# A change to a kernel

A Trainium2 kernel in Tile for eight cores. Each change is traced through the code before it is run; then its result is given, and at the end why.

## The inputs

From the reference program:

~~~python
D_MODEL = 1024
BATCH = 1
SEQ = 1024
DEPTH = 1
N_MIXERS = 3
MEM_LEN = 256
EPS = 1e-6
A_HEADS = 4
A_DQK = D_MODEL // 8
A_DV = D_MODEL // A_HEADS
A_CHUNK = 64
A_CONV = 4
A_IN = 2 * A_HEADS * A_DQK + 2 * A_HEADS * A_DV + 2 * A_HEADS
B_HEADS = 4
B_DK = D_MODEL // 8
B_DV = D_MODEL // B_HEADS
B_RANK = 16
B_TAU = 16.0
B_CHUNK = 32
B_IN = 2 * B_HEADS * B_DK + 2 * B_HEADS * B_DV + B_RANK
C_GROUP = 16
C_GROUPS = D_MODEL // C_GROUP
C_STATE = 64
DT_MIN = 1e-3
DT_MAX = 1e-1
X_HEADS = 4
X_DH = D_MODEL // X_HEADS
D_FF = ((8 * D_MODEL + 3 * 256 - 1) // (3 * 256)) * 256
kernel_name = 'hybrid_mlstm_gla_s5_xattn_swiglu'
F32 = jnp.float32
~~~

The reference program's inputs, by name, type and shape, before any split over the cores:

~~~text
x: bfloat16 [1, 1024, 1024]
mem: bfloat16 [1, 256, 1024]
norm_mix: bfloat16 [1, 1024]
norm_x: bfloat16 [1, 1024]
norm_ffn: bfloat16 [1, 1024]
norm_mem: bfloat16 [1024]
norm_final: bfloat16 [1024]
a_w_in: bfloat16 [1, 1024, 3080]
a_conv_w: bfloat16 [1, 4, 1024]
a_gate_b: bfloat16 [1, 8]
a_norm: bfloat16 [1, 1024]
a_w_out: bfloat16 [1, 1024, 1024]
b_w_in: bfloat16 [0, 1024, 3088]
b_gate_w2: bfloat16 [0, 16, 512]
b_gate_b: bfloat16 [0, 512]
b_norm: bfloat16 [0, 1024]
b_w_out: bfloat16 [0, 1024, 1024]
c_w_in: bfloat16 [0, 1024, 1024]
c_lam_re: bfloat16 [0, 64, 64]
c_lam_im: bfloat16 [0, 64, 64]
c_log_dt: bfloat16 [0, 64]
c_b_re: bfloat16 [0, 64, 64, 16]
c_b_im: bfloat16 [0, 64, 64, 16]
c_c_re: bfloat16 [0, 64, 16, 64]
c_c_im: bfloat16 [0, 64, 16, 64]
c_d: bfloat16 [0, 1024]
c_w_gate: bfloat16 [0, 1024, 1024]
c_b_gate: bfloat16 [0, 1024]
c_w_out: bfloat16 [0, 1024, 1024]
x_w_q: bfloat16 [1, 1024, 1024]
x_w_kv: bfloat16 [1, 1024, 2048]
x_w_o: bfloat16 [1, 1024, 1024]
f_w_gate: bfloat16 [1, 1024, 2816]
f_w_up: bfloat16 [1, 1024, 2816]
f_w_down: bfloat16 [1, 2816, 1024]
~~~

## The kernel

This version passes the check below. Parts that the changes do not touch are left out, as marked.

~~~python
import concourse.bass as bass
from concourse import mybir
from concourse.libnrt import PhysicalAddress, get_dma_mask_from_physical, logical_to_physical_core_id
from concourse.masks import make_identity
BF = mybir.dt.bfloat16
F32 = mybir.dt.float32
F16 = mybir.dt.float16
ACT = mybir.ActivationFunctionType
ALU = mybir.AluOpType
ENG = mybir.EngineType
# ... lines 11 to 17 stand in the diff
        "mem": (None, "hbm", None),
# ... lines 19 to 47 stand in the diff
    with ExitStack() as es:
        _body(tc, ins, outs, es)
def _body(tc, ins, outs, es):
    nc = tc.nc
    v, s, g, pe, sp = nc.vector, nc.scalar, nc.gpsimd, nc.tensor, nc.sync
    pid = nc.partition_id()
    head = pid // 2
    half = pid % 2
    x = ins["x"]
    w_in = ins["a_w_in"][0]
    con = es.enter_context(tc.sbuf_pool(name="con", bufs=1))
    ar = es.enter_context(tc.sbuf_pool(name="ar", bufs=1))
    ps = es.enter_context(tc.psum_pool(name="ps", bufs=4))
    es.enter_context(tc.manual_schedule(engines={ENG.PE, ENG.Activation, ENG.DVE, ENG.SP, ENG.Pool}))
    KB = 1024
    def A(kb, shape, dt, name):
        return ar.tile(shape, dt, name=name, offset=int(round(kb * KB)))
    def mm(shape, name, dt=F32):
        return ps.tile(shape, dt, name=name, tag="mm", bufs=4)
    def tr(shape, name, dt=F16):
        return ps.tile(shape, dt, name=name, tag="tr", bufs=2)
    def one(shape, name, tag, dt=F32):
        return ps.tile(shape, dt, name=name, tag=tag, bufs=1)
    def dep(inst, on):
        tc.add_manual_dep(inst.ins, on.ins.name, mybir.DependencyInfo(mybir.DependencyClass.Sync, mybir.DependencyReason.DATA))
    chain = []
    def load(out, in_, after=None, window=3):
        i = sp.dma_start(out=out, in_=in_)
        if window and len(chain) >= window:
            dep(i, chain[-window])
        if after is not None:
            dep(i, after)
        chain.append(i)
        return i
    xt = [A(2 * c, [128, 1024], BF, f"x{c}") for c in range(4)]
    wqk = A(8, [128, 8, 256], BF, "wqk")
    wk = A(12, [128, 8, 256], BF, "wk")
    wq = A(16, [128, 8, 256], BF, "wq")
    wqT = A(20, [128, 2, 1024], BF, "wqT")
    memt = A(24, [128, 1024], BF, "memt")
    memT = A(26, [128, 8, 128], F16, "memT")
    wv = A(28, [128, 8, 256], BF, "wv")
    wo = A(32, [128, 2, 1024], BF, "wo")
    wvo = A(36, [128, 8, 512], BF, "wvo")
    z = A(44, [128, 2, 520], F16, "z")
    kT = A(46.5, [128, 2, 128], F16, "kT")
    vT = A(47, [128, 2, 128], BF, "vT")
    xT = A(48, [128, 8, 516], F16, "xT")
    xhn = A(56.5, [3, 1024], F16, "xhn")
    mub = A(60, [128, 512], F32, "mub")
    mb = A(62, [128, 512], F32, "mb")
    mbm = A(64, [128, 4, 128], F32, "mbm")
    qd = A(66, [128, 512], F32, "qd")
    dd = [A(o, [128, 512 - 128 * i], F32, f"d{i}") for i, o in enumerate((68, 70, 120, 121))]
    qkT = A(72, [128, 2, 512], F16, "qkT")
    sg = A(74, [128, 4, 256], F32, "sg")
    vx = A(78, [128, 4, 258], F16, "vx")
    pts = [A(80.25 + 1 * c, [128, 512 - 128 * c], F16, f"p{c}") for c in range(3)] + [A(83.25, [128, 128], F16, "p3")]
    str_ = A(84, [128, 8, 264], F16, "str")
    kw = A(88.25, [128, 4, 128], F16, "kw")
    hs = A(89.25, [128, 8, 2, 64], F16, "hs")
    qb = A(91.25, [128, 512], F16, "qb")
    yb = [A(92.25 + 0.5 * i, [128, 256], F16, f"y{i}") for i in range(4)]
    st = A(94.25, [128, 264], F16, "st")
    c0 = A(94.8125, [128, 264], F16, "c0")
# ... lines 113 to 128 stand in the diff
    hb1 = A(L + 40, [128, 1024], F16, "hb1")
# ... lines 130 to 147 stand in the diff
    for i in range(2):
        s.dma_start(out=vecA[8 + 4 * i:12 + 4 * i, :], in_=ins["a_conv_w"][0][:, bass.ds(head * 128 + 512 * i, 128)])
    wg8 = con.tile([128, 8, 8], BF, name="wg8")
    for c in range(4):
        load(xt[c][:], x[0, bass.ds(half * 512 + c * 128, 128), :], window=0)
    load(xh[:], x[0, bass.ds(half * 509, 3), :], window=0)
    load(wg8[:], kp(w_in[:, 3072:3080]), window=0)
    load(wqk[:, :, 128:256], kp(w_in[:, bass.ds(512 + head * 128, 128)]), window=0)
    load(wqk[:, :, 0:128], kp(w_in[:, bass.ds(head * 128, 128)]), window=0)
    load(wvo[:, :, 0:256], kp(w_in[:, bass.ds(1024 + head * 256, 256)]))
    load(memt[:], ins["mem"][0])
    load(wk[:], kp(ins["x_w_kv"][0][:, bass.ds(head * 256, 256)]))
    load(wq[:], kp(ins["x_w_q"][0]))
    load(wvo[:, :, 256:512], kp(w_in[:, bass.ds(2048 + head * 256, 256)]))
    load(wv[:], kp(ins["x_w_kv"][0][:, bass.ds(1024 + head * 256, 256)]))
    load(wo[:], kp(ins["x_w_o"][0]))
    idf = con.tile([128, 128], F32, name="idf")
    make_identity(nc, idf[:])
    ident = con.tile([128, 128], BF, name="ident")
    v.tensor_copy(ident[:], idf[:])
    idh = con.tile([128, 128], F16, name="idh")
    v.tensor_copy(idh[:], idf[:])
    ones = con.tile([128, 128], F32, name="ones")
    g.memset(ones[:], 1.0)
    tri = con.tile([128, 128], F32, name="tri")
    g.affine_select(out=tri[:], in_=ones[:], compare_op=ALU.is_ge, fill=0.0, base=0, pattern=[[1, 128]], channel_multiplier=-1)
    bigm = con.tile([128, 128], F32, name="bigm")
    g.memset(bigm[:], -BIG)
    g.affine_select(out=bigm[:], in_=bigm[:], compare_op=ALU.is_ge, fill=BIG, base=0,
                    pattern=[[1, 128]], channel_multiplier=-1)
    sel = con.tile([128, 4, 128], F32, name="sel")
    v.tensor_copy(sel[:], idf[:, 0:4].unsqueeze(2).broadcast_to([128, 4, 128]))
    rT = con.tile([128, 128], F32, name="rT")
    v.memset(rT[:], 0.0)
    Ml = con.tile([128, 128], F32, name="Ml")
    v.memset(Ml[:], 0.0)
    two = con.tile([128, 2], F32, name="two")
    g.memset(two[:, 0:1], 0.0)
    g.memset(two[:, 1:2], 1.0)
    epsc = con.tile([128, 1], F32, name="epsc")
    g.memset(epsc[:], EPS)
    hf = con.tile([128, 1], F32, name="hf")
    v.tensor_copy(hf[:], two[:, bass.ds(half, 1)])
    lfp = con.tile([128, 5], F32, name="lfp")
    g.memset(lfp[:, 0:1], 0.0)
    msg = con.tile([128, 4], F32, name="msg")
    g.memset(msg[:], 0.0)
    g.memset(vx[:, :, 256:258], 1.0)
    g.memset(st[:, 256:264], 0.0)
    gb = con.tile([128, 8], BF, name="gb")
    g.dma_start(out=gb[:], in_=ins["a_gate_b"][0:1, :].broadcast_to([128, 8]))
    vecB = con.tile([26, 128], BF, name="vecB")
    g.dma_start(out=vecB[0:8, :], in_=ins["norm_mem"].rearrange("(k p) -> k p", p=128))
    g.dma_start(out=vecB[8:16, :], in_=ins["norm_x"][0].rearrange("(k p) -> k p", p=128))
    g.dma_start(out=vecB[16:24, :], in_=ins["norm_ffn"][0].rearrange("(k p) -> k p", p=128))
    g.dma_start(out=vecB[24:26, :], in_=ins["a_norm"][0].rearrange("(k p) -> k p", p=128))
    s.preload_act_table_set("natural_log_exp_and_others")
    wz = con.tile([128, 512], BF, name="wz")
    v.memset(wz[:], 0.0)
    def warm_pe(n):
        p = mm([128, 512], "pwz")
        for _ in range(n):
            pe.matmul(p[:], wz[:, 0:128], wz[:], start=True, stop=True)
    def rstd(r, ss, n=1024.0):
        s.activation(r, ss, ACT.Ln, scale=1.0 / n, bias=epsc[0:r.shape[0], :])
        s.activation(r, r, ACT.Exp, scale=-0.5)
    def sumsq(eng, src, out, n=128):
        if eng == "s":
            s.activation(junks[0:n, 0:src.shape[-1]], src, ACT.Square, accum_out=out)
        else:
            v.scalar_tensor_tensor(out=junkv[0:n, 0:src.shape[-1]], in0=src, scalar=1.0, in1=src, op0=ALU.mult, op1=ALU.mult, accum_out=out)
    ssx = con.tile([128, 5], F32, name="ssx")
    rx = con.tile([128, 5], F32, name="rx")
    v.memset(ssx[:], 1.0)
    warm_pe(10)
    pga = tr([128, 16], "pga", BF)
    pe.transpose(pga[:], vecA[:], ident[0:16, 0:16])
    ga = con.tile([128, 16], F32, name="ga")
    v.tensor_copy(ga[:], pga[:])
    gmix = ga[:, 0:8]
    for m in range(8):
        g.tensor_scalar(out=dg[:, m, :], in0=ident[:], scalar1=ga[:, 8 + m:9 + m], scalar2=None, op0=ALU.mult)
# ... lines 230 to 232 left out
    for k in range(8):
        pt = (mm if k % 2 else tr)([128, 512], f"ptr{k}", BF)
        for c in range(4):
            pe.transpose(pt[:, c * 128:(c + 1) * 128], xt[c][:, k * 128:(k + 1) * 128], ident[:])
        if k in (1, 4, 6):
            s.activation(xT[:, k, 4:516], pt[:], ACT.Copy, scale=gmix[:, k:k + 1])
        else:
            v.tensor_scalar(out=xT[:, k, 4:516], in0=pt[:], scalar1=gmix[:, k:k + 1], scalar2=None, op0=ALU.mult)
    sumsq("s", xt[3][:], ssx[:, 3:4])
    sumsq("v", xh[:], ssx[0:3, 4:5], n=3)
    rstd(rx[:], ssx[:])
    pk = mm([128, 512], "pk")
    for k in range(8):
        pe.matmul(pk[:], wqk[:, k, 128:256], xT[:, k, 4:516], start=(k == 0), stop=(k == 7))
    pg = one([128, 4, 8], "pg", "b0")
# ... lines 248 to 250 left out
    prT = tr([4, 128], "prT", F32)
    pe.transpose(prT[:], rx[:, 0:4], idf[:])
    v.tensor_copy(rT[0:4, :], prT[:])
    v.tensor_scalar(out=xhn[:], in0=xh[:], scalar1=rx[0:3, 4:5], scalar2=None, op0=ALU.mult)
    gt = con.tile([128, 4, 8], F32, name="gt")
    v.tensor_tensor(out=gt[:], in0=pg[:], in1=rx[:, 0:4].unsqueeze(2).broadcast_to([128, 4, 8]), op=ALU.mult)
    v.tensor_tensor(out=gt[:], in0=gt[:], in1=gb[:].unsqueeze(1).broadcast_to([128, 4, 8]), op=ALU.add)
# ... lines 258 to 262 left out
    v.scalar_tensor_tensor(out=ng[:], in0=fg, scalar=-1.0, in1=fg, op0=ALU.mult, op1=ALU.min)
    v.tensor_copy(ig[:], gt[:, :, bass.ds(head, 1)])
    ig = ig[:, :, 0]
    s.activation(ng[:], ng[:], ACT.Exp)
    s.activation(ng[:], ng[:], ACT.Ln, bias=1.0)
    pq = mm([128, 512], "pq")
    def qproj(ks):
        for k in ks:
            pe.matmul(pq[:], wqk[:, k, 0:128], xT[:, k, 4:516], start=(k == 0), stop=(k == 7))
    qproj(range(0, 2))
    prb = mm([128, 512], "prb")
    for c in range(4):
        pe.matmul(prb[:, c * 128:(c + 1) * 128], sel[:, c, :], rT[:], start=True, stop=True)
    s.copy(rb[:], prb[:])
    pth = tr([128, 8, 4], "pth", F16)
    for k in range(8):
        pe.transpose(pth[:, k, 0:3], xhn[:, k * 128:(k + 1) * 128], idh[0:3, 0:3])
    v.tensor_tensor(out=xT[:, :, 1:4], in0=pth[:, :, 0:3], in1=gmix.unsqueeze(2).broadcast_to([128, 8, 3]), op=ALU.mult)
    lf = con.tile([128, 4], F32, name="lf")
    v.scalar_tensor_tensor(out=lf[:], in0=fg, scalar=0.0, in1=ng[:], op0=ALU.min, op1=ALU.subtract)
    v.tensor_tensor_scan(out=lfp[:, 1:5], data0=ones[:, 0:4], data1=lf[:], initial=0.0, op0=ALU.mult, op1=ALU.add)
    v.tensor_tensor(out=z[:, 1, 4:516], in0=pk[:], in1=rb[:], op=ALU.mult)
    rxh = con.tile([128, 4], F32, name="rxh")
    v.tensor_scalar(out=rxh[:], in0=rx[:, 0:4], scalar1=0.5, scalar2=None, op0=ALU.mult)
    qproj(range(2, 5))
    ph = one([128, 2, 4], "ph", "b1")
    for i in (1, 0):
        for k in range(8):
            pe.matmul(ph[:, i, 0:3], wqk[:, k, i * 128:(i + 1) * 128], xT[:, k, 1:4], start=(k == 0), stop=(k == 7))
    v.tensor_scalar(out=z[:, :, 1:4], in0=ph[:, :, 0:3], scalar1=hf[:], scalar2=None, op0=ALU.mult)
    pF = tr([128, 8], "pF", F32)
    pe.matmul(pF[:, 0:5], ones[:], lfp[:], start=True, stop=False)
    pe.matmul(pF[:, 0:4], tri[:], lf[:], start=False, stop=True)
    u = con.tile([128, 4], F32, name="u")
    v.tensor_tensor(out=u[:], in0=ig, in1=pF[:, 0:4], op=ALU.subtract)
    Fc = con.tile([128, 5], F32, name="Fc")
    v.tensor_copy(Fc[:], pF[:, 0:5])
    qproj(range(5, 8))
    ssm = con.tile([128, 1], F32, name="ssm")
    rm = con.tile([128, 1], F32, name="rm")
    sumsq("s", memt[:], ssm[:])
    rstd(rm[:], ssm[:])
    def conv_mm(i):
        p = mm([128, 512], f"pc{i}")
        for j in range(4):
            pe.matmul(p[:], dg[:, 4 * i + j, :], z[:, i, 1 + j:513 + j], start=(j == 0), stop=(j == 3))
        s.activation(ee[i][:], p[:], ACT.Tanh, scale=0.5)
        return p
    def conv_act(i, p):
        v.scalar_tensor_tensor(out=qkT[:, i, :], in0=ee[i][:], scalar=1.0, in1=p[:], op0=ALU.add, op1=ALU.mult)
    def vproj(c2):
        p = mm([128, 2, 256], f"pv{c2}")
        for c in (2 * c2, 2 * c2 + 1):
            for k in range(8):
                pe.matmul(p[:, c % 2, :], xT[:, k, 4 + c * 128:132 + c * 128], wvo[:, k, 0:256], start=(k == 0), stop=(k == 7))
        for c in (2 * c2, 2 * c2 + 1):
            s.activation(vx[:, c, 0:256], p[:, c % 2, :], ACT.Copy, scale=rx[:, c:c + 1])
    def oproj(c2, which):
        p = mm([128, 2, 256], f"po{c2}{which[0]}")
        for c in which:
            for k in range(8):
                pe.matmul(p[:, c, :], xT[:, k, 4 + (2 * c2 + c) * 128:132 + (2 * c2 + c) * 128], wvo[:, k, 256:512], start=(k == 0), stop=(k == 7))
        for c in which:
            s.activation(sg[:, 2 * c2 + c, :], p[:, c, :], ACT.Tanh, scale=rxh[:, 2 * c2 + c:2 * c2 + c + 1])
    pc1 = conv_mm(1)
    puT = tr([4, 128], "puT", F32)
    pe.transpose(puT[:], u[:], idf[:])
    v.tensor_tensor_scan(out=Ml[0:4, :], data0=ones[0:4, :], data1=puT[:], initial=-1e30, op0=ALU.mult, op1=ALU.max)
    v.tensor_tensor(out=z[:, 0, 4:516], in0=pq[:], in1=rb[:], op=ALU.mult)
    pgb = tr([128, 26], "pgb", BF)
    pe.transpose(pgb[:], vecB[:], ident[0:26, 0:26])
    conv_act(1, pc1)
    gn = con.tile([128, 26], F32, name="gn")
    v.tensor_copy(gn[:], pgb[:])
    gmem, gffn = gn[:, 0:8], gn[:, 16:24]
    pmb = one([128, 512], "pmb", "b0")
    for c in range(4):
        pe.matmul(pmb[:, c * 128:(c + 1) * 128], sel[:, c, :], Ml[:], start=True, stop=True)
    pmt = tr([128, 4], "pmt", F32)
    pe.transpose(pmt[:], Ml[0:4, :], idf[0:4, 0:4])
    vproj(0)
    v.tensor_copy(mub[:, 0:128], pmb[:, 0:128])
    for c in range(1, 4):
        v.tensor_scalar(out=mub[:, c * 128:(c + 1) * 128], in0=pmb[:, c * 128:(c + 1) * 128], scalar1=mub[:, c * 128 - 1:c * 128], scalar2=None, op0=ALU.max)
    nme = con.tile([128, 1], F32, name="nme")
    v.tensor_scalar(out=nme[:], in0=mub[:, 511:512], scalar1=0.0, scalar2=-1.0, op0=ALU.max, op1=ALU.mult)
    v.tensor_tensor(out=msg[:, 0:1], in0=Fc[:, 4:5], in1=nme[:], op=ALU.subtract)
    rec = con.tile([128, 8, 4], F32, name="rec")
    _broadcast(tc, rec, rec[:], msg[:], "R p f -> S p R f", "repeat")
    ws = con.tile([128, 4], F32, name="ws")
    s.activation(ws[:], u[:], ACT.Exp, bias=nme[:])
    muc = con.tile([128, 4], F32, name="muc")
    v.tensor_copy(muc[:, 0:1], pmt[:, 0:1])
    v.tensor_tensor(out=muc[:, 1:4], in0=pmt[:, 1:4], in1=mub[:].rearrange("p (c t) -> p c t", c=4)[:, 0:3, 127], op=ALU.max)
    ptk = tr([128, 512], "ptk", F16)
    for c in range(4):
        pe.transpose(ptk[:, c * 128:(c + 1) * 128], qkT[:, 1, c * 128:(c + 1) * 128], idh[:])
    for c in range(4):
        v.tensor_scalar(out=kw[:, c, :], in0=ptk[:, c * 128:(c + 1) * 128], scalar1=ws[:, c:c + 1], scalar2=None, op0=ALU.mult)
    vproj(1)
    SC = 0.25 * 128.0 ** -0.5
    pc0 = conv_mm(0)
    memn = memt[:].bitcast(F16)
    v.tensor_scalar(out=memn, in0=memt[:], scalar1=rm[:], scalar2=None, op0=ALU.mult)
    pst = one([128, 512], "pst", "b1")
    for c in range(4):
# ... lines 369 to 375 stand in the diff
        pw = tr([128, 1024], f"pw{e}", BF)
        for k in range(8):
            pe.transpose(pw[:, k * 128:(k + 1) * 128], wq[:, k, e * 128:(e + 1) * 128], ident[:])
        s.copy(wqT[:, e, :], pw[:])
    src = head * 2
    m0 = con.tile([128, 1], F32, name="m0")
    v.tensor_tensor(out=memT[:], in0=pmm[:], in1=gmem.unsqueeze(2).broadcast_to([128, 8, 128]), op=ALU.mult)
    conv_act(0, pc0)
    v.tensor_tensor(out=m0[:], in0=rec[:, bass.ds(src, 1), 0], in1=hf[:], op=ALU.mult)
    v.tensor_scalar(out=mb[:], in0=mub[:], scalar1=m0[:], scalar2=None, op0=ALU.max)
    enm = con.tile([128, 4], F32, name="enm")
    v.scalar_tensor_tensor(out=enm[:], in0=muc[:], scalar=m0[:], in1=Fc[:, 0:4], op0=ALU.max, op1=ALU.add)
    gxs = con.tile([128, 8], F32, name="gxs")
    v.tensor_scalar(out=gxs[:], in0=gn[:, 8:16], scalar1=1.0 / 16, scalar2=None, op0=ALU.mult)
    gan = con.tile([128, 2], F32, name="gan")
    v.tensor_scalar(out=gan[:], in0=gn[:, 24:26], scalar1=0.5, scalar2=None, op0=ALU.mult)
    def decay(c):
        n = 512 - c * 128
        if c < 3:
            s.activation(dd[c][:, 128:n], mb[:, (c + 1) * 128:512], ACT.Exp, scale=-1.0, bias=u[:, c:c + 1])
        s.activation(dd[c][:, 0:128], mbm[:, c, :], ACT.Exp, scale=-1.0, bias=u[:, c:c + 1])
# ... lines 397 to 441 stand in the diff
    for j in range(4):
        for c in range(j + 1):
            pe.matmul(pn[j][:, 0:257], pts[c][:, (j - c) * 128:(j - c + 1) * 128], vx[:, c, 0:257], start=(c == 0), stop=False)
        pe.matmul(pn[j][:, 0:257], qb[:, j * 128:(j + 1) * 128], c0[:, 0:257], start=False, stop=True)
        v.scalar_tensor_tensor(out=sg[:, j, :], in0=sg[:, j, :], scalar=1.0, in1=pn[j][:, 0:256], op0=ALU.add, op1=ALU.mult)
        v.tensor_copy(dn[:, j:j + 1], pn[j][:, 256:257])
        s.activation(junks[:, 0:256], pn[j][:, 0:256], ACT.Square, accum_out=ssh[:, j:j + 1])
    pvm = one([128, 2, 128], "pvm", "b0")
# ... lines 450 to 455 stand in the diff
    v.scalar_tensor_tensor(out=dn[:], in0=dn[:], scalar=256.0 * EPS, in1=dn[:], op0=ALU.mult, op1=ALU.mult)
    v.tensor_tensor(out=ssh[:], in0=ssh[:], in1=dn[:], op=ALU.add)
    v.tensor_copy(vT[:], pvm[:])
    ch = con.tile([128, 4], F32, name="ch")
    s.activation(ch[:], ssh[:], ACT.Ln, scale=1.0 / 256)
    s.activation(ch[:], ch[:], ACT.Exp, scale=-0.5)
    py = [tr([128, 512], f"py{k}", F16) for k in range(2)]
    for j in range(4):
        if j == 1:
            s.activation(yb[j][:], sg[:, j, :], ACT.Copy, scale=ch[:, j:j + 1])
        else:
            v.tensor_scalar(out=yb[j][:], in0=sg[:, j, :], scalar1=ch[:, j:j + 1], scalar2=None, op0=ALU.mult)
        for k in range(2):
            pe.transpose(py[k][:, j * 128:(j + 1) * 128], yb[j][:, k * 128:(k + 1) * 128], idh[:])
# ... lines 470 to 475 stand in the diff
            pe.matmul(pvl[:], vT[:, e, :], wo[:, e, n * 512:(n + 1) * 512], start=(e == 0), stop=(e == 1))
        (s.copy if n else v.tensor_copy)(vl[:, n * 512:(n + 1) * 512], pvl[:])
    _broadcast(tc, va, va[:], vl[:], "R p f -> S p R f", "repeat")
    warm_pe(7)
    for k in range(8):
        load(wout[:, k, :], ins["a_w_out"][0][k * 128:(k + 1) * 128, :])
# ... lines 482 to 495 stand in the diff
    ss1 = con.tile([128, 2], F32, name="ss1")
    def wo_mm(n, ks):
        for k in ks:
            hh = k // 2
            pe.matmul(po[n][:], ha[:, k % 2, 2 * hh:2 * hh + 2, :], wout[:, k, hv[n]], start=(k == 0), stop=(k == 7))
    def to_ptb(dst, src_t, n, idt):
        for k in range(4):
            pe.transpose(dst[n][:, k, :], src_t[:, (4 * n + k) * 128:(4 * n + k + 1) * 128], idt[:])
    wo_mm(0, range(8))
    v.tensor_tensor(out=hb1[:, hv[0]], in0=po[0][:], in1=xres[:, hv[0]], op=ALU.add)
    sumsq("s", hb1[:, hv[0]], ss1[:, 0:1])
    wo_mm(1, range(6))
    to_ptb(ptb, hb1, 0, idh)
    s.copy(hT1[:, 0:4, :], ptb[0][:])
    wo_mm(1, range(6, 8))
    v.tensor_tensor(out=hb1[:, hv[1]], in0=po[1][:], in1=xres[:, hv[1]], op=ALU.add)
    sumsq("s", hb1[:, hv[1]], ss1[:, 1:2])
    r1 = con.tile([128, 1], F32, name="r1")
    mx = con.tile([128, 4], F32, name="mx")
    sm = con.tile([128, 4], F32, name="sm")
# ... lines 516 to 522 stand in the diff
    to_ptb(ptb, hb1, 1, idh)
# ... lines 524 to 533 stand in the diff
        one_ = slice(hh, hh + 1)
        v.tensor_reduce(out=mx[:, one_], in_=psc[hh][:], axis=mybir.AxisListType.X, op=ALU.max)
        v.tensor_scalar(out=mx[:, one_], in0=mx[:, one_], scalar1=r1[:], scalar2=-1.0, op0=ALU.mult, op1=ALU.mult)
        s.activation(pr[:, hh, :], psc[hh][:], ACT.Exp, scale=r1[:], bias=mx[:, one_], accum_out=sm[:, one_])
    def normalise(hh):
        one_ = slice(hh, hh + 1)
        v.reciprocal(sm[:, one_], sm[:, one_])
        v.tensor_scalar(out=pr[:, hh, :], in0=pr[:, hh, :], scalar1=sm[:, one_], scalar2=None, op0=ALU.mult)
    def to_pT(b):
# ... lines 543 to 630 stand in the diff
        v.tensor_tensor(out=h3[:, hv[n]], in0=pd[n][:], in1=h2[:, hv[n]], op=ALU.add)
        sumsq("s", h3[:, hv[n]], ss3[:, n:n + 1])
    g.tensor_tensor(out=hg[:, hv[0]], in0=h3[:, hv[0]], in1=gfin[:, hv[0]], op=ALU.mult)
    v.tensor_tensor(out=hg[:, hv[1]], in0=h3[:, hv[1]], in1=gfin[:, hv[1]], op=ALU.mult)
    v.tensor_tensor(out=r3[:], in0=ss3[:, 0:1], in1=ss3[:, 1:2], op=ALU.add)
# ... lines 636 to 648 stand in the diff
~~~

## The check

Each version is built for the chip and then run in the instruction-level simulator with its race detector on. The run must end, and the outputs must be finite and agree with the reference within bounds. A version can fail by a data race, a semaphore race, a deadlock, NaN or inf, wrong values, a read of memory that it has not written, or a refusal by the build. The simulator fills memory that was never written with NaN and refuses most reads of bytes that still belong to an earlier tile. Tile gives a tile its slot at its first write; tiles of one tag take their slots in the order in which the code first writes them, while other ready work may be reordered; a deadlock over slots is found when the kernel is built.

## Change 1, to the kernel above

~~~diff
--- before.py
+++ after.py
@@ -11,7 +11,9 @@
 GROUPS = [list(range(8))]
 EPS = 1e-6
 BIG = 3.0e38
-NCH = 11
+WIDTHS = (256, 256, 256, 256, 256, 128)
+NCH = len(WIDTHS)
+PAIRS = [[0, 1], [2, 3], [4, 5], [6, 7]]
 def input_shard_spec():
     head = ("core_a", "core_b")
     return {
@@ -19,29 +21,43 @@
         "x_w_q": (None, None, head),
         "x_w_o": (None, head, None),
         "a_norm": (None, head),
+        "f_w_gate": (None, None, "hbm"),
+        "f_w_up": (None, None, "hbm"),
+        "f_w_down": (None, "hbm", None),
     }
 def _broadcast(tc, out_tile, out_ap, in_ap, pattern, mode):
     with tc.collective(replica_groups=GROUPS, shared_outs=[out_tile[:]], sems=1) as cc:
         (recv,) = cc.sems
         inc = cc.remote_dma_broadcast_einops(out_ap, in_ap, remote_sem=recv, **{mode: pattern})
         cc.wait_inc(recv, inc, acquire=[out_tile[:]])
-def _gather_to_rank0(tc, out_tile, in_tile):
+def _phys(arm):
+    rank = arm.logical % 8
+    return rank, [logical_to_physical_core_id(arm.logical - rank + r, arm.node_id_4, trn_type="TRN2") for r in range(8)]
+def _swap_in_pair(tc, out_tile, in_tile):
+    with tc.collective(replica_groups=GROUPS, shared_outs=[out_tile[:]], sems=1, alternate_barrier_sems=True) as cc:
+        (recv,) = cc.sems
+        for arm in tc.SwitchCoreId([ENG.Pool], n=128):
+            rank, phys = _phys(arm)
+            mask = get_dma_mask_from_physical(phys[rank], phys[rank ^ 1])
+            to = PhysicalAddress.from_phys(phys[rank ^ 1], node_id=arm.node_id_4)
+            cc.remote_dma(out_tile[:], in_tile[:], remote_sem=recv, pid=to.pnc, routing_id=to.rid, dma_engine_mask=mask)
+            cc.wait_inc(recv, bin(mask).count("1"), acquire=[out_tile[:]])
+def _gather_to_rank0(tc, same_die, other_die, in_tile):
     halves = (slice(0, 512), slice(512, 1024))
-    with tc.collective(replica_groups=GROUPS, shared_outs=[out_tile[:]], sems=3) as cc:
+    landing = [same_die, *other_die]
+    with tc.collective(replica_groups=GROUPS, shared_outs=[t[:] for t in landing], sems=3) as cc:
         for arm in tc.SwitchCoreId([ENG.Pool], n=128):
-            rank = arm.logical % 8
-            phys = [logical_to_physical_core_id(arm.logical - rank + r, arm.node_id_4, trn_type="TRN2") for r in range(8)]
+            rank, phys = _phys(arm)
             masks = [get_dma_mask_from_physical(p, phys[0]) for p in phys]
             engines = [bin(m).count("1") for m in masks]
             if rank == 0:
-                cc.wait_entry_barrier(synchronizes=[out_tile[:]])
-                cc.wait_inc(cc.sems[0], sum(engines[1:4]), acquire=[out_tile[:, 1:4, :]])
-                for h in range(2):
-                    cc.wait_inc(cc.sems[1 + h], sum(engines[4:]), acquire=[out_tile[:, 4:8, halves[h]]])
+                cc.wait_entry_barrier(synchronizes=[t[:] for t in landing])
+                for i, n in enumerate((sum(engines[1:4]), sum(engines[4:]), sum(engines[4:]))):
+                    cc.wait_inc(cc.sems[i], n, acquire=[landing[i][:]])
                 continue
             to = PhysicalAddress.from_phys(phys[0], node_id=arm.node_id_4)
-            for n, cols in enumerate([slice(0, 1024)] if rank < 4 else halves):
-                cc.remote_dma(out_tile[:, rank, cols], in_tile[:, cols], remote_sem=cc.sems[0 if rank < 4 else 1 + n],
+            for i, dst, cols in ((0, same_die, slice(0, 1024)),) if rank < 4 else ((1, other_die[0], halves[0]), (2, other_die[1], halves[1])):
+                cc.remote_dma(dst[:, rank - (1 if rank < 4 else 4), :], in_tile[:, cols], remote_sem=cc.sems[i],
                               pid=to.pnc, routing_id=to.rid, dma_engine_mask=masks[rank])
 def kernel(tc, ins, outs):
     from contextlib import ExitStack
@@ -113,16 +129,21 @@
     wout = A(96, [128, 8, 1024], BF, "wout")
     ha = A(112, [128, 2, 8, 64], F16, "ha")
     vl = A(114, [128, 1024], BF, "vl")
-    al = A(116, [128, 8, 128], F16, "al")
+    als = [A(116 + i, [128, 4, 128], F16, f"al{i}") for i in range(2)]
     xres = A(118, [128, 1024], BF, "xres")
     xh = A(120, [3, 1024], BF, "xh")
     ee = [A(122 + 2 * i, [128, 512], F32, f"e{i}") for i in range(2)]
     rb = A(126, [128, 512], F32, "rb")
     dg = A(128, [128, 8, 128], BF, "dg")
-    wgu = [A(12 * c, [128, 8, 2, 256], BF, f"wgu{c}") for c in range(NCH)]
-    wd = [A(12 * c + 8, [128, 2, 1024], BF, f"wd{c}") for c in range(NCH)]
+    wgu = [A(12 * c, [128, 8, 2, w], BF, f"wgu{c}") for c, w in enumerate(WIDTHS)]
+    wd = [A(12 * c + w // 32, [128, w // 128, 1024], BF, f"wd{c}") for c, w in enumerate(WIDTHS)]
+    hx = A(96, [128, 513], F32, "hx")
+    hy = A(98.5, [128, 513], F32, "hy")
+    sent = A(101, [128, 1024], F32, "sent")
+    got = A(105, [128, 1024], F32, "got")
+    aTs = [[A(84 + 3 * o + 0.5 * c, [128, 2, 128], BF, f"aT{o}_{c}") for c in range(NCH)] for o in range(2)]
     L = 132
-    aa = A(L, [128, 8, 8, 128], F16, "aa")
+    aas = [A(L + 8 * i, [128, 8, 4, 128], F16, f"aa{i}") for i in range(2)]
     va = A(L + 16, [128, 8, 1024], BF, "va")
     h1 = A(L + 32, [128, 1024], F32, "h1")
     h2 = A(L + 36, [128, 1024], F32, "h2")
@@ -130,18 +151,20 @@
     hT1 = A(L + 42, [128, 8, 128], F16, "hT1")
     pr = A(L + 44, [128, 4, 256], BF, "pr")
     pT = A(L + 46, [128, 8, 128], BF, "pT")
-    hT2 = A(L + 48, [128, 8, 128], BF, "hT2")
     gfin = A(L + 50, [128, 1024], BF, "gfin")
     junkv = A(L + 52, [128, 1024], BF, "junkv")
     junks = A(L + 54, [128, 1024], BF, "junks")
     hb2 = A(L + 40, [128, 1024], BF, "hb2")
     slb = [A(L + 42 + i, [128, 256], F32, f"sl{i}") for i in range(2)]
     ab = [A(L + 44 + 0.5 * i, [128, 256], BF, f"a{i}") for i in range(3)]
-    aTb = [A(L + 46 + 0.5 * i, [128, 2, 128], BF, f"aT{i}") for i in range(3)]
     h3 = A(L, [128, 1024], F32, "h3")
     hg = A(L + 4, [128, 1024], F32, "hg")
     fo = A(L + 8, [128, 1024], BF, "fo")
-    fa = A(L + 16, [128, 8, 1024], BF, "fa")
+    same_die = A(L + 16, [128, 3, 1024], BF, "same_die")
+    other_die = [A(L + 22 + 4 * i, [128, 4, 512], BF, f"other_die{i}") for i in range(2)]
+    hT2 = hx[:, 0:512].bitcast(BF).rearrange("p (k t) -> p k t", k=8)
+    hTy = hy[:, 0:512].bitcast(BF).rearrange("p (k t) -> p k t", k=8)
+    r2, ry = (t[:, 512:513] for t in (hx, hy))
     kp = lambda ap: ap.rearrange("(k p) n -> p k n", p=128)
     vecA = con.tile([16, 128], BF, name="vecA")
     s.dma_start(out=vecA[0:8, :], in_=ins["norm_mix"][0].rearrange("(k p) -> k p", p=128))
@@ -369,7 +392,7 @@
         pe.matmul(pst[:, 0:257], kw[:, c, :], vx[:, c, 0:257], start=(c == 0), stop=(c == 3))
     st_done = v.tensor_copy(st[:, 0:257], pst[:, 0:257])
     _broadcast(tc, str_, str_[:], st[:], "R p f -> S p R f", "repeat")
-    pmm = tr([128, 8, 128], "pmm", F16)
+    pmm = mm([128, 8, 128], "pmm", F16)
     for k in range(8):
         pe.transpose(pmm[:, k, :], memn[:, k * 128:(k + 1) * 128], idh[:])
     for e in range(2):
@@ -397,45 +420,49 @@
     pSs = {}
     def scores_in(c):
         n = 512 - c * 128
-        pSs[c] = mm([128, 512], f"pS{c}")
+        pSs[c] = mm([128, 512], f"pS{c}") if c < 2 else one([128, 512], f"pS{c}", f"b{c - 2}")
         pe.matmul(pSs[c][:, 0:n], qkT[:, 1, c * 128:(c + 1) * 128], qkT[:, 0, c * 128:512], start=True, stop=True)
     def weigh(c):
         n = 512 - c * 128
         v.scalar_tensor_tensor(out=pts[c][:, 0:n], in0=pSs[c][:, 0:n], scalar=SC, in1=dd[c][:, 0:n], op0=ALU.mult, op1=ALU.mult)
-    oproj(0, (0,))
+    def a_part(q):
+        pa = mm([128, 4, 128], f"pa{q}")
+        for k in range(4):
+            for e in range(2):
+                pe.matmul(pa[:, k, :], wqT[:, e, (q * 4 + k) * 128:(q * 4 + k + 1) * 128], kT[:, e, :], start=(e == 0), stop=(e == 1))
+        return pa
+    def a_out(q, pa):
+        return v.tensor_tensor(out=als[q][:], in0=pa[:], in1=gxs[:, q * 4:q * 4 + 4].unsqueeze(2).broadcast_to([128, 4, 128]), op=ALU.mult)
+    def a_send(q):
+        _broadcast(tc, aas[q], aas[q][:].rearrange("p r k m -> p r (k m)"), als[q][:].rearrange("p k m -> p (k m)"), "R p f -> S p R f", "repeat")
+    oproj(0, (0, 1))
+    v.tensor_tensor(out=mbm[:], in0=mb[:].rearrange("p (c t) -> p c t", c=4), in1=bigm[:].unsqueeze(1).broadcast_to([128, 4, 128]), op=ALU.max)
     pkm = mm([128, 4, 128], "pkm")
     for i in range(2):
         for k in range(8):
             pe.matmul(pkm[:, i, :], wk[:, k, i * 128:(i + 1) * 128], memT[:, k, :], start=(k == 0), stop=(k == 7))
-    v.tensor_copy(kT[:], pkm[:, 0:2, :])
-    v.tensor_tensor(out=mbm[:], in0=mb[:].rearrange("p (c t) -> p c t", c=4), in1=bigm[:].unsqueeze(1).broadcast_to([128, 4, 128]), op=ALU.max)
     s.activation(qd[:], mb[:], ACT.Exp, scale=-1.0, bias=m0[:])
     decay(0)
-    oproj(0, (1,))
-    v.scalar_tensor_tensor(out=qb[:], in0=qkT[:, 0, :], scalar=SC, in1=qd[:], op0=ALU.mult, op1=ALU.mult)
-    pas = []
-    for q in range(2):
-        pa = mm([128, 4, 128], f"pa{q}")
-        for k in range(4):
-            for e in range(2):
-                pe.matmul(pa[:, k, :], wqT[:, e, (q * 4 + k) * 128:(q * 4 + k + 1) * 128], kT[:, e, :], start=(e == 0), stop=(e == 1))
-        al_done = v.tensor_tensor(out=al[:, q * 4:q * 4 + 4, :], in0=pa[:], in1=gxs[:, q * 4:q * 4 + 4].unsqueeze(2).broadcast_to([128, 4, 128]), op=ALU.mult)
-    _broadcast(tc, aa, aa[:].rearrange("p r k m -> p r (k m)"), al[:].rearrange("p k m -> p (k m)"), "R p f -> S p R f", "repeat")
     decay(1)
     decay(2)
     decay(3)
     s.activation(enm[:], enm[:], ACT.Exp, scale=-1.0)
+    v.scalar_tensor_tensor(out=qb[:], in0=qkT[:, 0, :], scalar=SC, in1=qd[:], op0=ALU.mult, op1=ALU.mult)
+    v.tensor_copy(kT[:], pkm[:, 0:2, :])
     scores_in(0)
     weigh(0)
-    scores_in(1)
-    weigh(1)
     oproj(1, (0, 1))
     s.preload_act_table_set("natural_log_exp_and_others")
+    scores_in(1)
+    scores_in(2)
+    scores_in(3)
+    pa = a_part(0)
+    weigh(1)
+    weigh(2)
+    weigh(3)
+    al_done = a_out(0, pa)
+    a_send(0)
     v.tensor_scalar(out=c0[:, 0:257], in0=str_[:, bass.ds(src, 1), 0:257].rearrange("p o f -> p (o f)"), scalar1=hf[:], scalar2=None, op0=ALU.mult)
-    scores_in(2)
-    weigh(2)
-    scores_in(3)
-    weigh(3)
     pn = [mm([128, 512], f"pn{j}") for j in range(4)]
     ssh = con.tile([128, 4], F32, name="ssh")
     dn = con.tile([128, 4], F32, name="dn")
@@ -450,6 +477,7 @@
     for i in range(2):
         for k in range(8):
             pe.matmul(pvm[:, i, :], wv[:, k, i * 128:(i + 1) * 128], memT[:, k, :], start=(k == 0), stop=(k == 7))
+    pa = a_part(1)
     ndn = con.tile([128, 4], F32, name="ndn")
     v.scalar_tensor_tensor(out=ndn[:], in0=dn[:], scalar=-1.0, in1=enm[:], op0=ALU.mult, op1=ALU.max)
     v.tensor_tensor(out=dn[:], in0=dn[:], in1=ndn[:], op=ALU.max)
@@ -470,6 +498,8 @@
     s.activation(hs[:, :, 0, :], py[0][:].rearrange("p (s t) -> p s t", s=8), ACT.Copy, scale=gan[:, 0:1])
     hs_done = v.tensor_scalar(out=hs[:, :, 1, :], in0=py[1][:].rearrange("p (s t) -> p s t", s=8), scalar1=gan[:, 1:2], scalar2=None, op0=ALU.mult)
     _broadcast(tc, ha, ha[:], hs[:], "R p S k t -> S p k R t", "rearrange")
+    a_out(1, pa)
+    a_send(1)
     for n in range(2):
         pvl = one([128, 512], f"pvl{n}", f"b{1 - n}")
         for e in range(2):
@@ -482,14 +512,13 @@
     load(xres[0:64, :], x[0, bass.ds(pid * 64, 64), :], after=st_done)
     load(xres[64:128, :], x[0, bass.ds(pid * 64 + 512, 64), :])
     load(gfin[:], ins["norm_final"][:].unsqueeze(0).broadcast_to([128, 1024]))
-    for c in range(NCH):
-        for i, w in enumerate(("f_w_gate", "f_w_up")):
-            if c < 2:
-                for q in range(2):
-                    load(wgu[c][:, 4 * q:4 * q + 4, i, :], kp(ins[w][0][q * 512:(q + 1) * 512, c * 256:(c + 1) * 256]), after=hs_done if (c, i, q) == (1, 0, 0) else None)
-            else:
-                load(wgu[c][:, :, i, :], kp(ins[w][0][:, c * 256:(c + 1) * 256]))
-        load(wd[c][:], kp(ins["f_w_down"][0][c * 256:(c + 1) * 256, :]), after=al_done if c == 0 else None)
+    for c, w in enumerate(WIDTHS):
+        cols = slice(c * 256, c * 256 + w)
+        for i, name in enumerate(("f_w_gate", "f_w_up")):
+            for q in range(2 if c < 2 else 1):
+                ks = slice(4 * q, 4 * q + 4) if c < 2 else slice(0, 8)
+                load(wgu[c][:, ks, i, :], kp(ins[name][0][ks.start * 128:ks.stop * 128, cols]), after=hs_done if (c, i, q) == (1, 0, 0) else None)
+        load(wd[c][:], kp(ins["f_w_down"][0][cols, :]), after=al_done if c == 0 else None)
     hv = [slice(0, 512), slice(512, 1024)]
     po = [one([128, 512], f"pw_{n}", f"b{n}") for n in range(2)]
     ptb = [tr([128, 4, 128], f"pt1_{n}", F16) for n in range(2)]
@@ -516,7 +545,7 @@
     psc = [mm([128, 256], f"psc{hh}") for hh in range(4)]
     def score(hh, ks):
         for k in ks:
-            pe.matmul(psc[hh][:], hT1[:, k, :], aa[:, 2 * hh:2 * hh + 2, k, :], start=(k == 0), stop=(k == 7))
+            pe.matmul(psc[hh][:], hT1[:, k, :], aas[k // 4][:, 2 * hh:2 * hh + 2, k % 4, :], start=(k == 0), stop=(k == 7))
     lo, hi = range(4), range(4, 8)
     score(0, lo)
     score(1, lo)
@@ -524,10 +553,9 @@
     v.tensor_copy(hT1[:, 4:8, :], ptb[1][:])
     v.tensor_tensor(out=r1[:], in0=ss1[:, 0:1], in1=ss1[:, 1:2], op=ALU.add)
     rstd(r1[:], r1[:])
-    score(2, lo)
     score(0, hi)
     score(1, hi)
-    score(2, hi)
+    score(2, range(8))
     score(3, range(8))
     ppt = [tr([128, 4, 128], f"ppt{b}", BF) for b in range(2)]
     def softmax(hh):
@@ -543,88 +571,98 @@
         for i in range(4):
             hh = 2 * b + i // 2
             pe.transpose(ppt[b][:, i, :], pr[:, hh, (i % 2) * 128:(i % 2 + 1) * 128], ident[:])
-    def times_v(b):
-        for n in range(2):
-            for k in range(4 * b, 4 * b + 4):
-                pe.matmul(po2[n][:], pT[:, k, :], va[:, k, hv[n]], start=(k == 0), stop=(k == 7))
     softmax(0)
     softmax(1)
     normalise(0)
+    softmax(2)
     normalise(1)
-    v.tensor_tensor(out=h1[:, hv[0]], in0=po[0][:], in1=xres[:, hv[0]], op=ALU.add)
     po2 = [mm([128, 512], f"po2_{n}") for n in range(2)]
     to_pT(0)
-    softmax(2)
-    s.copy(pT[:, 0:4, :], ppt[0][:])
+    v.tensor_copy(pT[:, 0:4, :], ppt[0][:])
     softmax(3)
     normalise(2)
     normalise(3)
-    v.tensor_tensor(out=h1[:, hv[1]], in0=po[1][:], in1=xres[:, hv[1]], op=ALU.add)
-    times_v(0)
+    for n in range(2):
+        v.tensor_tensor(out=h1[:, hv[n]], in0=po[n][:], in1=xres[:, hv[n]], op=ALU.add)
+    def times_v(n, ks):
+        for k in ks:
+            pe.matmul(po2[n][:], pT[:, k, :], va[:, k, hv[n]], start=(k == 0), stop=(k == 7))
+    times_v(0, lo)
+    times_v(1, range(0, 2))
     to_pT(1)
-    v.tensor_copy(pT[:, 4:8, :], ppt[1][:])
+    s.copy(pT[:, 4:8, :], ppt[1][:])
+    times_v(1, range(2, 4))
     ptc = [tr([128, 4, 128], f"pt2_{n}", BF) for n in range(2)]
     ss2 = con.tile([128, 2], F32, name="ss2")
-    for k in hi:
-        pe.matmul(po2[0][:], pT[:, k, :], va[:, k, hv[0]], start=False, stop=(k == 7))
+    times_v(0, hi)
     v.tensor_tensor(out=hb2[:, hv[0]], in0=po2[0][:], in1=h1[:, hv[0]], op=ALU.add)
     sumsq("s", hb2[:, hv[0]], ss2[:, 0:1])
-    for k in hi:
-        if k == 7:
-            to_ptb(ptc, hb2, 0, ident)
-        pe.matmul(po2[1][:], pT[:, k, :], va[:, k, hv[1]], start=False, stop=(k == 7))
+    times_v(1, range(4, 7))
+    to_ptb(ptc, hb2, 0, ident)
+    times_v(1, range(7, 8))
     v.tensor_tensor(out=hT2[:, 0:4, :], in0=ptc[0][:], in1=gffn[:, 0:4].unsqueeze(2).broadcast_to([128, 4, 128]), op=ALU.mult)
     v.tensor_tensor(out=hb2[:, hv[1]], in0=po2[1][:], in1=h1[:, hv[1]], op=ALU.add)
     pgu = {}
-    def gu_mm(c, ks):
-        if c not in pgu:
-            pgu[c] = mm([128, 512], f"pgu{c}")
+    hTs, rs = (hT2, hTy), (r2, ry)
+    def gu_mm(o, c, ks):
+        if (o, c) not in pgu:
+            pgu[o, c] = mm([128, 2 * WIDTHS[c]], f"pgu{o}_{c}")
         for k in ks:
-            pe.matmul(pgu[c][:], hT2[:, k, :], wgu[c][:, k, :, :].rearrange("p a n -> p (a n)"), start=(k == 0), stop=(k == 7))
-    gu_mm(0, lo)
+            pe.matmul(pgu[o, c][:], hTs[o][:, k, :], wgu[c][:, k, :, :].rearrange("p a n -> p (a n)"), start=(k == 0), stop=(k == 7))
+    gu_mm(0, 0, lo)
     to_ptb(ptc, hb2, 1, ident)
     for k in range(2):
         s.activation(hT2[:, 4 + k, :], ptc[1][:, k, :], ACT.Copy, scale=gffn[:, 4 + k:5 + k])
     v.tensor_tensor(out=hT2[:, 6:8, :], in0=ptc[1][:, 2:4, :], in1=gffn[:, 6:8].unsqueeze(2).broadcast_to([128, 2, 128]), op=ALU.mult)
     sumsq("s", hb2[:, hv[1]], ss2[:, 1:2])
-    gu_mm(1, lo)
-    r2 = con.tile([128, 1], F32, name="r2")
-    v.tensor_tensor(out=r2[:], in0=ss2[:, 0:1], in1=ss2[:, 1:2], op=ALU.add)
-    rstd(r2[:], r2[:])
+    gu_mm(0, 1, lo)
+    for t_ in (same_die, *other_die):
+        g.memset(t_[:], 0.0)
+    s2 = con.tile([128, 1], F32, name="s2")
+    v.tensor_tensor(out=s2[:], in0=ss2[:, 0:1], in1=ss2[:, 1:2], op=ALU.add)
+    s.activation(s2[:], s2[:], ACT.Ln, scale=1.0 / 1024, bias=epsc[:])
+    s.activation(r2, s2[:], ACT.Exp, scale=-0.5)
+    _swap_in_pair(tc, hy, hx)
     for n in range(2):
         v.tensor_tensor(out=h2[:, hv[n]], in0=po2[n][:], in1=h1[:, hv[n]], op=ALU.add)
-    gu_mm(0, hi)
-    gu_mm(1, hi)
+    gu_mm(0, 0, hi)
+    gu_mm(0, 1, hi)
+    def act(o, c):
+        p, w = pgu.pop((o, c)), WIDTHS[c]
+        i = o * NCH + c
+        s.activation(slb[i % 2][:, 0:w], p[:, 0:w], ACT.Silu, scale=rs[o])
+        v.scalar_tensor_tensor(out=ab[i % 3][:, 0:w], in0=p[:, w:2 * w], scalar=rs[o], in1=slb[i % 2][:, 0:w], op0=ALU.mult, op1=ALU.mult)
+    def act_t(o, c):
+        i, n = o * NCH + c, WIDTHS[c] // 128
+        pat = tr([128, 2, 128], f"pat{i}", BF)
+        for k in range(n):
+            pe.transpose(pat[:, k, :], ab[i % 3][:, k * 128:(k + 1) * 128], ident[:])
+        v.tensor_copy(aTs[o][c][:, 0:n, :], pat[:, 0:n, :])
+    def down(o, pd, n, cs):
+        for c in cs:
+            for k in range(WIDTHS[c] // 128):
+                pe.matmul(pd[n][:], aTs[o][c][:, k, :], wd[c][:, k, hv[n]], start=(c == 0 and k == 0), stop=(c == NCH - 1))
+    seq = [(o, c) for o in range(2) for c in range(NCH)]
+    for i, (o, c) in enumerate(seq):
+        if i > 1:
+            gu_mm(o, c, range(8))
+        act(o, c)
+        if i >= 2:
+            act_t(*seq[i - 2])
+    pds = [mm([128, 512], f"pds{n}") for n in range(2)]
+    act_t(*seq[-2])
+    down(1, pds, 0, range(NCH - 2))
+    act_t(*seq[-1])
+    down(1, pds, 0, range(NCH - 2, NCH))
+    v.tensor_copy(sent[:, hv[0]], pds[0][:])
+    down(1, pds, 1, range(NCH))
+    s.copy(sent[:, hv[1]], pds[1][:])
+    _swap_in_pair(tc, got, sent)
     pd = [one([128, 512], f"pd{n}", f"b{n}") for n in range(2)]
-    def gu(c):
-        if c > 1:
-            gu_mm(c, range(8))
-        p = pgu.pop(c)
-        s.activation(slb[c % 2][:], p[:, 0:256], ACT.Silu, scale=r2[:])
-        v.scalar_tensor_tensor(out=ab[c % 3][:], in0=p[:, 256:512], scalar=r2[:], in1=slb[c % 2][:], op0=ALU.mult, op1=ALU.mult)
-    def act_t(c):
-        pat = tr([128, 2, 128], f"pat{c}", BF)
-        for k in range(2):
-            pe.transpose(pat[:, k, :], ab[c % 3][:, k * 128:(k + 1) * 128], ident[:])
-        v.tensor_copy(aTb[c % 3][:], pat[:])
-    def down(c, ns=(0, 1)):
-        for n in ns:
-            for k in range(2):
-                pe.matmul(pd[n][:], aTb[c % 3][:, k, :], wd[c][:, k, hv[n]], start=(c == 0 and k == 0), stop=(c == NCH - 1 and k == 1))
-    for c in range(NCH):
-        gu(c)
-        if c >= 2:
-            act_t(c - 2)
-        if c >= 3:
-            down(c - 3)
-    act_t(NCH - 2)
-    down(NCH - 3)
-    act_t(NCH - 1)
     for n in range(2):
-        down(NCH - 2, (n,))
-        down(NCH - 1, (n,))
+        down(0, pd, n, range(NCH))
+        v.tensor_tensor(out=h2[:, hv[n]], in0=h2[:, hv[n]], in1=got[:, hv[n]], op=ALU.add)
     s.preload_act_table_set("natural_log_exp_and_others")
-    g.memset(fa[:], 0.0)
     ss3 = con.tile([128, 2], F32, name="ss3")
     r3 = con.tile([128, 1], F32, name="r3")
     for n in range(2):
@@ -636,13 +674,13 @@
     rstd(r3[:], r3[:])
     v.tensor_scalar(out=fo[:, hv[0]], in0=hg[:, hv[0]], scalar1=r3[:], scalar2=None, op0=ALU.mult)
     s.activation(fo[:, hv[1]], hg[:, hv[1]], ACT.Copy, scale=r3[:])
-    _gather_to_rank0(tc, fa, fo)
+    _gather_to_rank0(tc, same_die, other_die, fo)
     ov = [outs[0][0, q * 512:(q + 1) * 512, :].rearrange("(r t) d -> t r d", t=64) for q in range(2)]
     rows = [slice(0, 64), slice(64, 128)]
     for q in range(2):
         (s, sp)[q].dma_start(out=ov[q][:, 0, :], in_=fo[rows[q], :])
     for q in range(2):
-        (s, sp)[q].dma_start(out=ov[q][:, 1:4, :], in_=fa[rows[q], 1:4, :])
+        (s, sp)[q].dma_start(out=ov[q][:, 1:4, :], in_=same_die[rows[q], :, :])
     for n in range(2):
         for q in range(2):
-            (s, sp)[q].dma_start(out=ov[q][:, 4:8, hv[n]], in_=fa[rows[q], 4:8, hv[n]])
+            (s, sp)[q].dma_start(out=ov[q][:, 4:8, hv[n]], in_=other_die[n][rows[q], :, :])
~~~

### Trace

1. Hunks in order.
   - Constants: `WIDTHS` replaces `NCH = 11`; `PAIRS` is defined.
   - Sharding: the three FFN weights are split over "hbm".
   - Helpers: `_phys` and `_swap_in_pair` are new; the gather lands in three tiles.
   - Layout: `als`, `aas`, `wgu`, `wd`, `hx`, `hy`, `sent`, `got`, `aTs`, `same_die`, `other_die`; `hT2`, `hTy`, `r2`, `ry` become views.
   - `pmm` moves from tag "tr" to "mm".
   - Scores 2 and 3 take b0 and b1; the `a` projection is split into two sends.
   - Weight loads follow `WIDTHS`.
   - `score` reads `aas`; softmax and `times_v` are reordered.
   - The FFN runs for own rows (o=0) and partner rows (o=1), with swaps before and after.
   - Output stores read the new landing tiles.

2. Do the widths fit the shards? `D_FF` = ((8192+767)//768)*256 = 11*256 = 2816. Half is 1408, and 5*256+128 = 1408. The last trip, c=5, takes columns 1280:1408 and ends exactly at the shard. `mem` already carries "hbm" and its 256 rows load as 128, so "hbm" splits by two. `score` combines `2 * hh:2 * hh + 2`, so ranks 2h and 2h+1 hold the two memory halves of one head. Rank^1 is therefore the core with the other half, and the swap partner is right.

3. Addresses, in KiB. `wgu[c]` takes 32w bytes: 8 at w=256, 4 at w=128. `wd[c]` starts at 12c+w/32. c=0: 0–8 and 8–12. c=3: 36–44 and 44–48. c=5: 60–64 and 64–66. No two chunks collide. `aTs` spans 84–87 and 87–90. `hx` takes 2052 bytes from 96, ending below 98.5; `hy` ends near 100.5; `sent` is 101–105, `got` 105–109. `aas` fill L to L+16. `same_die` is L+16–22 and `other_die` L+22–30, inside the dead `va`. No simultaneously live overlap appears.

4. Who used those bytes before? `hx`, `hy`, `sent` and `got` lie on `wout`, last read by `wo_mm(1, range(6, 8))`. `hT2` is first written after the attention product, which follows it. `aTs` lies on `str_`, `kw` and `hs`; `hs` is sent long before the first `act_t`. The weight loads cover `wqT` (`wd[1]` at 20–24), now read later by `a_part(1)`. That read depends on nothing from `wd[1]`, so the load merely waits. The tracked tile history orders these reuses.

5. Can the partner write `hy` while this core still reads `wout`? The swap names `shared_outs=[out_tile[:]]` over all eight cores, and the sends lie inside that collective. The gather's receive-only rank 0 calls `wait_entry_barrier` explicitly, while its senders call `remote_dma` directly, so the send carries the entry wait. The local tile must be free before readiness is announced. The same covers `got`.

6. Is all of `hx` written before it is sent? `hT2` columns 0:4 come from Vector, 4 and 5 from Scalar, 6:8 from Vector: 1024 bf16, which is 512 fp32 words. Word 512 is `r2`, written by the second `s.activation`. `_swap_in_pair(tc, hy, hx)` follows all of these. `hTy` and `ry` are views of `hy`, acquired whole by `wait_inc`. No NaN source remains there.

7. Counts: the receiver waits for `bin(mask).count("1")` of its own outgoing mask, while increments come from the partner's mask. Are they equal? The two cores are adjacent in one pair and swap roles, but the mask function's body is not printed. Equality is plausible, not shown.

8. Entry-barrier semaphores: may a fast pair enter swap 2 while a slow core still waits in swap 1? Yes. Receiving from a partner proves only that the partner passed, unlike a broadcast, where data arrives from all. Between the swaps, `alternate_barrier_sems=True` is the only line addressing this. If it alternates sets, swap 2's signals cannot satisfy swap 1's wait, and passing swap 2 proves that all passed swap 1. If the flag only picks one other fixed set, both swaps share it. The printed lines do not decide. The gather omits the flag. This stays the main doubt.

9. Tag "mm", four slots, in first-write order: pc0, pmm, po0, pkm, pS0, po1, pS1, pa0, pn0–3, pa1, pwz, psc0–3, po2_0, po2_1, pgu. pS0 and po1 take the slots freed by the `memT` write (pmm) and `conv_act(0, pc0)` (pc0), both earlier on Vector. pS1 needs po0's tanh. pa0 needs pkm freed by the `kT` copy, which precedes `weigh(0)`. pn0 to pn3 need `weigh(0)`, po1's tanh, `weigh(1)` and `a_out(0)`, all coded earlier. psc0–3 take pn2, pn3, pa1 and pwz; `a_out(1, pa)` precedes them. No cycle appears.

10. Tags b0 and b1: pmb then pS2 then pvm; pst then pS3 then pvl0. pS2 is freed by `weigh(2)` before pvm. `pd` reuses the `pw_` banks after both `h1` additions. No wait turns back.

11. FFN loop by hand. i=0 and 1 only activate, their matmuls being done. i=2 runs `gu_mm(0,2)`, taking po2_0's slot after the `h2` sum, coded earlier. i=6 is (1,0): TensorE waits on `hy`; Pool has already reached that swap, since its memsets need only `va` free. i=11 is (1,5): PSUM [128,256], split at w=128. `ab[i % 3]` is written at i and read at i+2, before trip i+3 rewrites it.

12. `down(1, pds, 0, range(NCH - 2))` uses chunks 0–3; the loop's last `act_t(*seq[9])` made chunk 3. Then `seq[-2]` and `seq[-1]` supply 4 and 5. Start fires at c=0, k=0; chunk 5 has only k=0, so stop fires once. Each group sits in its own bank, which satisfies the Trainium skill's rule that a second `first_mm` must not enter an open group's bank × quadrant.

13. Values: core A computes its partial for the partner's rows in `pds` and sends it. It adds `got` to `h2`, then own `pd`. Both halves are summed once. `a_out(1, pa)` fills `als[1]`, and `score` reads `aas[k // 4]` at `k % 4`, matching the old eight-wide index.

14. Operands: the new Vector ops take at most one PSUM tensor (`p` with `slb`; `h2` with `got` in SBUF). Pool touches only SBUF. Scalar and Vector writes to PSUM are not added.

15. Gather: ranks 1–3 land at 0–2 of `same_die`, ranks 4–7 at 0–3 of each `other_die`. The Pool memsets precede the swaps and the gather's entry, and the stores read `[64,3,1024]` and `[64,4,512]`, matching `ov`. Ranks other than 0 read the zeros.

16. Weighing: layout, slots, arithmetic and accumulation close. The riskiest new access is the partner's remote write of `hy` over the dead `wout`, closed by `shared_outs=[out_tile[:]]` with the entry wait. The residue is the barrier reuse of step 8, which `alternate_barrier_sems=True` addresses, and the mask symmetry of step 7. The forecast is a pass, with a semaphore race as the likeliest alternative.

Verdict before the run: it passes the check (chance of passing: 70 in 100).

### Result

The version passed the check.

## Why change 1 passed

A near version read memory that it had not written, or went out of bounds:

~~~text
concourse.bass_interp.WorkerFailure: Worker process crashed during simulation: 1 (exit code 1), 7 (exit code 1), 8 (exit code 1)
Worker 1 raised RuntimeError: Attempt to read data for sbuf tensor hx_178 (id: 72) accessed memory that's potentially conflicting with
- wout_155 (line 80, id: 49)
(The other workers' errors are in this exception's `raised`, and on stderr.)
~~~

From that version to this one:

~~~diff
--- before.py
+++ after.py
@@ -138,6 +138,6 @@
     wgu = [A(12 * c, [128, 8, 2, w], BF, f"wgu{c}") for c, w in enumerate(WIDTHS)]
     wd = [A(12 * c + w // 32, [128, w // 128, 1024], BF, f"wd{c}") for c, w in enumerate(WIDTHS)]
-    hx = A(96, [128, 1032], BF, "hx")
-    hy = A(98.5, [128, 1032], BF, "hy")
+    hx = A(96, [128, 513], F32, "hx")
+    hy = A(98.5, [128, 513], F32, "hy")
     sent = A(101, [128, 1024], F32, "sent")
     got = A(105, [128, 1024], F32, "got")
@@ -163,7 +163,7 @@
     same_die = A(L + 16, [128, 3, 1024], BF, "same_die")
     other_die = [A(L + 22 + 4 * i, [128, 4, 512], BF, f"other_die{i}") for i in range(2)]
-    hT2 = hx[:, 0:1024].rearrange("p (k t) -> p k t", k=8)
-    hTy = hy[:, 0:1024].rearrange("p (k t) -> p k t", k=8)
-    r2, ry = (t[:, 1024:1026].bitcast(F32) for t in (hx, hy))
+    hT2 = hx[:, 0:512].bitcast(BF).rearrange("p (k t) -> p k t", k=8)
+    hTy = hy[:, 0:512].bitcast(BF).rearrange("p (k t) -> p k t", k=8)
+    r2, ry = (t[:, 512:513] for t in (hx, hy))
     kp = lambda ap: ap.rearrange("(k p) n -> p k n", p=128)
     vecA = con.tile([16, 128], BF, name="vecA")
~~~

The easiest place to break is the first swap's source. `_swap_in_pair(tc, hy, hx)` sends `in_tile[:]`, all of `hx`, which lies at 96 KiB on bytes that `wout` owned.

In this version `hx` is `[128, 513]` in F32, 2052 bytes per partition. The view `hT2` covers words 0 to 511: Vector writes blocks 0 to 3, Scalar 4 and 5, Vector 6 and 7. `r2` is word 512, written by `s.activation(r2, s2[:], ACT.Exp, scale=-0.5)`. So `hx = A(96, [128, 513], F32, "hx")` leaves no byte of the sent tile unwritten.

The near version had 1032 bf16 columns, 2064 bytes. `hT2` took 0 to 1023 and `r2` 1024 and 1025; columns 1026 to 1031, 12 bytes, had no writer. Its message names `hx_178` as read and `wout_155` as the conflicting tensor. It does not name the instruction; the whole-tile send is the only printed read that reaches those 12 bytes, as the printed compute reads stay within the two views.

The deciding rule comes from the checker, as stated and as the message shows: most reads of bytes still belonging to an earlier tile are refused. The partner's landing is covered by `shared_outs=[out_tile[:]]` and by `acquire=[out_tile[:]]`, for which later reads of `hy` wait. The chip was not run.

The trace in hindsight. The forecast was right. Step 6 decided it: 8 blocks of 128 bf16 make 512 words, `r2` is word 512, and 513 words are sent. Step 16 ranked the landing in `hy` as riskiest, whereas the near version failed on the source `hx`.



Step 5 inferred the entry wait from the gather's senders, and step 8 rested on the unprinted meaning of `alternate_barrier_sems=True`. Step 7 rested on an unprinted mask function. The pass shows only that the simulator found no fault in any of the three; it does not show what the flag does. Step 11's claim that Pool has already reached the swap was a guess, and `wait_inc` holds no engine by default.

To carry over. When a packed tile placed over a dead buffer is sent whole, add up the bytes its views write and compare them with the tile's full size; padding without a writer is still read by the send.
